# A change to a kernel

A Trainium2 kernel in raw Bass. Each change is traced through the code before it is run; then its result is given, and at the end why.

## The inputs

From the reference program:

~~~python
D_MODEL = 1024
BATCH = 1
SEQ = 512
DEPTH = 2
CHUNK = 64
N_EVEN = (DEPTH + 1) // 2
N_ODD = DEPTH // 2
EPS = 1e-6
NEG_INF = -1e30
A_WIDTH = 512
A_GROUPS = 8
CONV_W = 3
B_HEADS = 8
B_KV_HEADS = 2
B_HEAD_DIM = 64
WINDOW = 128
WINDOW_CHUNKS = WINDOW // CHUNK
GMLP_CHUNK = 128
C_WIDTH = 512
C_GROUPS = 8
MLA_HEADS = 8
Q_LORA = 384
KV_LORA = 256
NOPE_DIM = 64
ROPE_DIM = 32
V_DIM = 64
ROPE_THETA = 10000.0
Q_BLOCK = 128
FF_HIDDEN = -(-(8 * D_MODEL) // (3 * 256)) * 256
E_IN = 3 * A_WIDTH + (B_HEADS + 2 * B_KV_HEADS) * B_HEAD_DIM
E_MIX = A_WIDTH + B_HEADS * B_HEAD_DIM
E_SPLITS = [A_WIDTH, 2 * A_WIDTH, 3 * A_WIDTH,
            3 * A_WIDTH + B_HEADS * B_HEAD_DIM,
            3 * A_WIDTH + (B_HEADS + B_KV_HEADS) * B_HEAD_DIM]
O_IN = 2 * C_WIDTH + Q_LORA + KV_LORA + ROPE_DIM
O_MIX = C_WIDTH + MLA_HEADS * V_DIM
O_SPLITS = [C_WIDTH, 2 * C_WIDTH, 2 * C_WIDTH + Q_LORA, 2 * C_WIDTH + Q_LORA + KV_LORA]
_drawn_inputs = setup_inputs
def setup_inputs(seed: int = 0) -> dict:
    key = jax.random.key(seed)
    keys = jax.random.split(key, 24)
    counter = [0]
    def nxt():
        k = keys[counter[0]]
        counter[0] += 1
        return k
    def nrm(shape, scale):
        return scale * jax.random.normal(nxt(), shape, jnp.float32)
    def gain(shape):
        return 1.0 + 0.05 * jax.random.normal(nxt(), shape, jnp.float32)
    return {
        'x': nrm((BATCH, SEQ, D_MODEL), 1.0),
        'mix_norm': gain((DEPTH, D_MODEL)),
        'ffn_norm': gain((DEPTH, D_MODEL)),
        'w_ffn_in': nrm((DEPTH, D_MODEL, 2 * FF_HIDDEN), D_MODEL ** -0.5),
        'w_ffn_out': nrm((DEPTH, FF_HIDDEN, D_MODEL), FF_HIDDEN ** -0.5),
        'e_w_in': nrm((N_EVEN, D_MODEL, E_IN), D_MODEL ** -0.5),
        'e_conv': nrm((N_EVEN, CONV_W, A_WIDTH), CONV_W ** -0.5),
        'e_q_gain': gain((N_EVEN, B_HEAD_DIM)),
        'e_k_gain': gain((N_EVEN, B_HEAD_DIM)),
        'e_sinks': nrm((N_EVEN, B_HEADS), 1.0),
        'e_out_gain': gain((N_EVEN, E_MIX)),
        'e_w_out': nrm((N_EVEN, E_MIX, D_MODEL), E_MIX ** -0.5),
        'o_w_in': nrm((N_ODD, D_MODEL, O_IN), D_MODEL ** -0.5),
        'o_spatial': nrm((N_ODD, C_GROUPS, GMLP_CHUNK, GMLP_CHUNK), GMLP_CHUNK ** -0.5),
        'o_spatial_bias': 1.0 + nrm((N_ODD, C_GROUPS, GMLP_CHUNK), 0.1),
        'o_v_gain': gain((N_ODD, C_WIDTH)),
        'o_q_a_gain': gain((N_ODD, Q_LORA)),
        'o_kv_a_gain': gain((N_ODD, KV_LORA)),
        'o_w_uq': nrm((N_ODD, Q_LORA, MLA_HEADS * (NOPE_DIM + ROPE_DIM)), Q_LORA ** -0.5),
        'o_w_ukv': nrm((N_ODD, KV_LORA, MLA_HEADS * (NOPE_DIM + V_DIM)), KV_LORA ** -0.5),
        'o_q_gain': gain((N_ODD, NOPE_DIM + ROPE_DIM)),
        'o_k_gain': gain((N_ODD, NOPE_DIM + ROPE_DIM)),
        'o_out_gain': gain((N_ODD, O_MIX)),
        'o_w_out': nrm((N_ODD, O_MIX, D_MODEL), O_MIX ** -0.5),
    }
def setup_inputs(seed=0):
    import zlib
    import numpy as np
    out = dict(_drawn_inputs(seed))
    spreads = {}
    factors = {'o_v_gain': 4.391, 'o_q_a_gain': 3.913, 'o_q_gain': 3.8, 'o_k_gain': 4.626}
    for name, (base, spread) in spreads.items():
        noise = np.random.default_rng([zlib.crc32(name.encode()), seed]).standard_normal(out[name].shape)
        drawn = base * np.exp(spread * noise) if base else spread * noise
        out[name] = jnp.asarray(drawn.astype(out[name].dtype))
    for name, factor in factors.items():
        out[name] = (out[name] * factor).astype(out[name].dtype)
    return out
~~~

## The kernel

This version passes the check below. Parts that the changes do not touch are left out, as marked.

~~~python
from contextlib import ExitStack
import numpy as np
import concourse.bass as bass
from concourse import mybir
F32 = mybir.dt.float32
F32R = mybir.dt.float32r
BF16 = mybir.dt.bfloat16
ACT = mybir.ActivationFunctionType
ALU = mybir.AluOpType
AX = mybir.AxisListType.X
P = 128
S = 512
# ... lines 13 to 17 left out
EPS = 1e-6
HEADS = 8
QT = S // P
E_SCALE = 64 ** -0.5
O_SCALE = 96 ** -0.5
# ... lines 23 to 34 left out
TO_ROW_SCALE = (M_MIX0, M_FFN0, M_MIX1, M_FFN1)
G_FFN0, G_MIX1, G_FFN1, G_EA, G_EB, G_CONV, G_OOUT = 0, 8, 16, 24, 28, 32, 44
G_CQ, G_CKV, G_V, G_EQ, G_EK, G_OQE, G_OQO, G_OK, G_KR = 52, 55, 57, 61, 62, 63, 64, 65, 66
N_GAINS = 67
# ... lines 39 to 68 left out
def program(nc, x, mix_norm, ffn_norm, w_ffn_in, w_ffn_out, e_w_in, e_conv, e_q_gain, e_k_gain,
# ... lines 70 to 76 left out
    def at(name, shape, dt, offset):
        return nc.alloc_sbuf_tensor_at(name, shape, dt, offset=offset)
# ... lines 79 to 86 left out
    h_at = place[0]
# ... lines 88 to 101 left out
    eps_col = sb("eps_col", [P, 1])
# ... lines 103 to 107 left out
    row_scale = sb("row_scale", [P, S])
    acc = sb("acc", [P, S])
    temp_at = place[0]
    sq = sb("sq", [P, 2, S])
    y0 = sb("y0", [P, 2, S])
    rs = sb("rs", [P, 2, S])
    ffn_t = at("ffn_t", [P, 4, S], F32, temp_at)
    R = place[0]
    K = 1024
# ... lines 117 to 120 left out
    e_sc = at("e_sc", [P, 2, HEADS, 256], F32, R)
    yb_hi = at("yb_hi", [P, 4, S], F32R, R)
    yb_lo = at("yb_lo", [P, 4, S], F32R, R + 8 * K)
    alibi = at("alibi", [P, HEADS, 256], F32, R + 16 * K)
    e_pT = at("e_pT", [P, 4, S], F32, R + 24 * K)
    e_q = at("e_q", [P, 4, S], F32, R + 32 * K)
    e_k = at("e_k", [P, S], F32, R + 40 * K)
    e_vT = at("e_vT", [P, S], F32, R + 42 * K)
    e_v = at("e_v", [P, QT, P], F32, R + 44 * K)
    conv_h = at("conv_h", [P, 4, S], F32, R + 46 * K)
    conv_y = at("conv_y", [P, 4, S], F32, R + 54 * K)
    yb = at("yb", [P, 4, S], F32, R + 62 * K)
    ya_hi = at("ya_hi", [P, 4, S], F32R, R + 70 * K)
    ya_lo = at("ya_lo", [P, 4, S], F32R, R + 78 * K)
    gain_rows = at("gain_rows", [N_GAINS, P], F32, R + 86 * K)
    o_q = at("o_q", [P, HEADS, S], F32, R)
    yd_hi = at("yd_hi", [P, 4, S], F32R, R)
    yd_lo = at("yd_lo", [P, 4, S], F32R, R + 8 * K)
    o_k = at("o_k", [P, HEADS, S], F32, R + 16 * K)
# ... lines 140 to 146 stand in the diff
    kr = at("kr", [P, 2, S], F32, R + 52 * K)
    yc = at("yc", [P, 4, S], F32, R + 50 * K)
    o_pT = at("o_pT", [P, 2, 3, S], F32, h_at)
    k_sq = at("k_sq", [P, 2, S], F32, h_at + 12 * K)
    cq_hi = at("cq_hi", [P, 3, S], F32R, R + 56 * K)
    cq_lo = at("cq_lo", [P, 3, S], F32R, R + 62 * K)
    ckv = at("ckv", [P, 2, S], F32, R + 68 * K)
    w_spT = at("w_spT", [P, HEADS, P], F32, R + 68 * K)
    yd = at("yd", [P, 4, S], F32, R + 64 * K)
    v_c = at("v_c", [P, QT, S], F32, R + 72 * K)
    ckv_hi = at("ckv_hi", [P, 2, S], F32R, R + 80 * K)
    ckv_lo = at("ckv_lo", [P, 2, S], F32R, R + 84 * K)
    yc_hi = at("yc_hi", [P, 4, S], F32R, R + 72 * K)
    yc_lo = at("yc_lo", [P, 4, S], F32R, R + 80 * K)
    ps = ctx.enter_context(nc.psum_tensor("ps", [P, 8, S], F32))
    def sem(name):
        return ctx.enter_context(nc.semaphore(name))
# ... lines 164 to 184 left out
    h_summed = sem("h_summed")
    gains_turned = sem("gains_turned")
    gains_ready = sem("gains_ready")
    sums_ready = sem("sums_ready")
    rs_first = sem("rs_first")
    rs_square = sem("rs_square")
    rs_step = sem("rs_step")
    rs_ready = sem("rs_ready")
    rs_used = sem("rs_used")
# ... lines 194 to 272 left out
    cv_normed = sem("cv_normed")
    oq_squared = sem("oq_squared")
    oq_turned = sem("oq_turned")
    keys_done = sem("keys_done")
    ok_squared = sem("ok_squared")
    ok_gained = sem("ok_gained")
    ok_normed = sem("ok_normed")
    ov_act = sem("ov_act")
    ov_dve = sem("ov_dve")
    gates_mixed = sem("gates_mixed")
    gates_ready = sem("gates_ready")
# ... lines 284 to 287 left out
    yc_summed = sem("yc_summed")
    yc_normed = sem("yc_normed")
    yc_hi_ready = sem("yc_hi_ready")
    yc_lo_ready = sem("yc_lo_ready")
# ... lines 292 to 300 left out
    d_out = sem("d_out")
    yd_squared = sem("yd_squared")
    yd_summed = sem("yd_summed")
# ... lines 304 to 307 left out
    res_copied = sem("res_copied")
    out_summed = sem("out_summed")
    out_dve = sem("out_dve")
# ... lines 311 to 316 stand in the diff
        queue.dma_start(x_tok[:, :, c], x[0].rearrange("(t p) c -> p t c", p=P)[:, :, c]).then_inc(x_loaded[i], 16)
    @block.sync
    def _(sp):
# ... lines 320 to 324 left out
        def wide(n, w, rows, c0, cols):
            free(n)
            dst = raw[:, n % 2, 0:2 * cols].rearrange("p (k n) -> p k n", k=2)
            src = w[rows:rows + 256, c0:c0 + cols].rearrange("(k p) n -> p k n", p=P)
            sp.dma_start(dst, src).then_inc(raw_landed[n % 2], 16)
# ... lines 330 to 342 left out
        sp.dma_start(alibi[:, :, :], c_alibi.rearrange("p (h k) -> p h k", h=HEADS)).then_inc(alibi_loaded, 16)
# ... lines 344 to 397 left out
        for n in range(O_UQ[0], O_UKV):
# ... lines 399 to 403 left out
            dst = raw[:, n % 2, 0:768].rearrange("p (k n) -> p k n", k=3)
            src = o_w_uq[0].rearrange("(k p) n -> p k n", p=P)
            he, ho = 96 * 2 * j, 96 * (2 * j + 1)
            sp.dma_start(dst[:, :, 0:96], src[:, :, he:he + 96]).then_inc(raw_landed[n % 2], 16)
            sp.dma_start(dst[:, :, 128:160], src[:, :, ho + 64:ho + 96]).then_inc(raw_landed[n % 2], 16)
            sp.dma_start(dst[:, :, 192:256], src[:, :, ho:ho + 64]).then_inc(raw_landed[n % 2], 16)
# ... lines 410 to 423 left out
    def _(pool):
# ... lines 425 to 431 left out
        def row(dst, src):
            pool.dma_start(dst, src).then_inc(gain_rows_loaded, 16)
# ... lines 434 to 460 left out
        pool.dma_start(sinks[:, :], e_sinks[0:1, :].broadcast_to([P, HEADS])).then_inc(sinks_loaded, 16)
# ... lines 462 to 465 left out
        for j in range(4):
            pool.wait_ge(conv_in_scaled, j + 1)
            pool.tensor_tensor(conv_h[:, j, :], conv_h[:, j, :], row_scale[:, :], ALU.mult).then_inc(conv_in_ready, 1)
        for j in range(4):
            pool.wait_ge(conv_tap_c, j + 1)
            pool.tensor_tensor(conv_y[:, j, :], conv_y[:, j, :], row_scale[:, :], ALU.mult).then_inc(conv_y_scaled, 1)
        def scale_silus(layer):
            with pool.Fori(0, NG_FF // 2) as i:
                for t in range(4):
                    pool.wait_ge(silu_done, 22 * layer + t + 1 + 4 * i)
                    pool.tensor_tensor(ffn_t[:, t, :], ffn_t[:, t, :], row_scale[:, :], ALU.mult).then_inc(silu_scaled, 1)
            for t in range(2):
                pool.wait_ge(silu_done, 22 * layer + 20 + t + 1)
                pool.tensor_tensor(ffn_t[:, t, :], ffn_t[:, t, :], row_scale[:, :], ALU.mult).then_inc(silu_scaled, 1)
# ... lines 480 to 505 left out
        for n, h in enumerate((0, 2, 4, 6, 1, 3, 5, 7)):
# ... lines 507 to 509 left out
            pool.tensor_copy(o_k[a:a + 64, h, :], kr[a:a + 64, 1, :]).then_inc(kr_copied, 1)
        pool.wait_ge(kr_copied, HEADS)
        uq_swap(2)
        uq_swap(3)
        for h in range(HEADS):
            m = M_OQ + h
            pool.wait_ge(rs_ready, m + 1)
            pool.tensor_tensor(o_q[:, h, :], o_q[:, h, :], rs[:, m % 2, :], ALU.mult).then_inc(rs_used, 1)
        pool.wait_ge(rs_used, used_before(M_OQ + 7))
        for p in range(4):
# ... lines 520 to 526 stand in the diff
    def g_col(i, a=0, b=P):
        return gains[a:b, i:i + 1]
    def h_gain(rnd, ft):
        return mix0_gain[:, ft:ft + 1] if rnd == 0 else g_col({1: G_FFN0, 2: G_MIX1, 3: G_FFN1}[rnd] + ft)
    V_BANKS = ((0, 1), (3, 4))
    def k_square(p):
        return (sq, k_sq)[p // 2][:, p % 2, :]
    SCORE_ORDER = (3, 2, 0, 1)
    def p_cols(i):
        c0 = P * (i * (i + 1) // 2)
        return slice(c0, c0 + P * (i + 1))
    def q_sq(h):
        return sq[:, h % 2, :] if h % 4 < 2 else sq_more[:, h % 2, :]
# ... lines 540 to 543 left out
    def _(act):
# ... lines 545 to 549 left out
        def hi(n, shift=0, count=None):
# ... lines 551 to 555 left out
            else:
                act.wait_ge(raw_landed[n % 2], count)
# ... lines 558 to 562 left out
            for dst, src in pairs:
                ins = act.activation(dst, src, ACT.Copy)
            ins.then_inc(hi_done, 1)
        def through(p):
            while nxt[0] <= min(p + LEAD, N_LOADS - 1):
                hi(nxt[0])
                nxt[0] += 1
        def exp_table():
            act.activation(spare[:, :], eps_col[:, :], ACT.Exp)
        def rms_table():
            act.activation(spare[:, :], eps_col[:, :], ACT.Abs_reciprocal_sqrt)
        def h_high(rnd, ft):
            act.wait_ge(x_ready, 8 * rnd + ft + 1)
            act.activation(h_hi[:, ft, :], xT[:, ft, :], ACT.Copy, scale=h_gain(rnd, ft)).then_inc(h_hi_ready, 1)
        def h_square(rnd, ft):
            f = 8 * rnd + ft
            if ft >= 2:
                act.wait_ge(h_summed, f - 1)
            act.activation(sq[:, ft % 2, :], xT[:, ft, :], ACT.Square).then_inc(h_squared, 1)
        def fin(rnd, ft):
            h_high(rnd, ft)
# ... lines 584 to 597 stand in the diff
        act.wait_ge(mix0_loaded, 16)
        h_high(0, 0)
        h_high(0, 1)
# ... lines 601 to 603 left out
        for ft in range(2, DT):
# ... lines 605 to 609 left out
        through(3)
        for j in range(4):
            act.wait_ge(e_q_scaled, j + 1)
# ... lines 613 to 619 stand in the diff
        act.activation(sq[:, 0, :], e_k[:, :], ACT.Square).then_inc(e_k_squared, 1)
        rms(M_EQ, ps[:, 6, :], 1)
        rms(M_EQ + 1, ps[:, 7, :], 1)
# ... lines 623 to 629 left out
        def e_exp(i):
            lo, o = (128 if i == 0 else 0), 8 * (i % 2)
            if i == 0:
                exp_table()
            act.wait_ge(a_neg_max, i + 1)
            act.wait_ge(a_sink_diff, i + 1)
            for h in range(HEADS):
                act.activation(e_sc[:, i % 2, h, lo:], e_sc[:, i % 2, h, lo:], ACT.Exp,
                               bias=tiny[:, o + 1, h:h + 1],
                               accum_out=tiny[:, o + 3, h:h + 1]).then_inc(a_exp_done, 1)
            act.activation(tiny[:, o + 4, :], tiny[:, o + 2, :], ACT.Exp).then_inc(a_sink_exp, 1)
# ... lines 641 to 662 left out
        for j in range(4):
            act.wait_ge(conv_h_ready, j + 1)
            act.activation(conv_y[:, j, :], conv_h[:, j, :], ACT.Copy, scale=g_col(G_CONV + 8 + j)).then_inc(conv_tap_a, 1)
# ... lines 666 to 673 left out
        for j0 in (0, 2):
# ... lines 675 to 677 left out
            for j in (j0, j0 + 1):
# ... lines 679 to 681 left out
                act.activation(sq[:, j % 2, :], conv_y[:, j, :], ACT.Square).then_inc(ya_squared, 1)
# ... lines 683 to 695 left out
        def ffn(layer, bank0):
# ... lines 697 to 701 left out
            def group(t0, dst, shift):
# ... lines 703 to 706 left out
                for t in range(2):
                    act.wait_ge(hidden_ready, 1 + c + t0 + t + 1 + shift)
                    act.activation(dst[:, t, :], ffn_t[:, (t0 + t) % 4, :], ACT.Copy).then_inc(hidden_hi, 1)
# ... lines 710 to 727 left out
        for ft in range(4):
            fin(2, ft)
        through(FFN_OUT[0] + 21)
        for ft in range(4, 8):
# ... lines 732 to 741 left out
        for j in range(3):
# ... lines 743 to 745 left out
            act.activation(sq[:, j % 2, :], cq[:, j, :], ACT.Square).then_inc(cq_squared, 1)
# ... lines 747 to 752 left out
        for j in range(2):
            act.wait_ge(ckv_scaled, j + 1)
            act.activation(sq[:, j, :], ckv[:, j, :], ACT.Square).then_inc(ckv_squared, 1)
        act.wait_ge(ckv_scaled, 3)
        act.wait_ge(ckv_summed, 2)
        act.activation(sq[:, 0, :], kr[:, 0, :], ACT.Square).then_inc(ckv_squared, 1)
# ... lines 759 to 773 left out
        for t in range(QT):
            act.activation(v_c[:, t, :], ps[:, t, :], ACT.Gelu_apprx_tanh, scale=tiny[:, 6, t:t + 1]).then_inc(cv_ready, 1)
        def q_squares(j, b0):
            act.wait_ge(load_used, O_UQ[j] + 1)
            for i in range(2):
                h = 2 * j + i
                if h >= 4:
                    act.wait_ge(sums_ready, M_OQ + h - 3)
                elif h >= 2:
                    act.wait_ge(spatial_turned, 2)
                act.activation(q_sq(h), ps[:, b0 + i, :], ACT.Square).then_inc(oq_squared, 1)
# ... lines 785 to 794 left out
        for t in range(QT):
# ... lines 796 to 798 left out
            act.activation(kr[:, 0, :], v_c[:, t, :], ACT.Square, accum_out=tiny[:, 7, t:t + 1]).then_inc(cv_squared, 1)
# ... lines 800 to 803 left out
        act.activation(tiny[:, 13, 0:4], tiny[:, 8, 0:4], ACT.Square, scale=float((0.5 / 512) ** 0.5)
# ... lines 805 to 816 left out
        def key_squares(half):
            act.wait_ge(keys_done, half + 1)
            act.wait_ge(sums_ready, M_OK)
            for j in range(2):
                act.activation(k_square(2 * half + j), ps[:, 4 + 2 * half + j, :], ACT.Square).then_inc(ok_squared, 1)
        def value_copy(half):
            act.wait_ge(load_used, O_UKV + half + 1)
            act.activation(o_v[:, 0:2, 256 * half:256 * half + 256],
                           ps[:, V_BANKS[half][0], :].rearrange("p (t c) -> p t c", t=2), ACT.Copy).then_inc(ov_act, 1)
        key_squares(0)
# ... lines 827 to 839 stand in the diff
                act.wait_ge(sums_ready, M_OK + 4)
            else:
                act.wait_ge(yc_summed, j - 1)
# ... lines 843 to 850 stand in the diff
            for n, i in enumerate(SCORE_ORDER):
                if n:
                    act.wait_ge(d_neg_max, QT * h + (1, 3, 3, 4)[n])
                act.activation(o_p[:, h % 2, p_cols(i)], score(i), ACT.Exp,
                               bias=tiny[:, o + 1, i:i + 1],
                               accum_out=tiny[:, o + 2, i:i + 1]).then_inc(d_exp_done, 1)
        def o_out(j):
            act.wait_ge(d_values, j + 1)
            act.activation(yd[:, j, :], ps[:, 7, :], ACT.Copy).then_inc(d_out, 1)
            act.wait_ge(d_out, j + 1)
            if j >= 2:
# ... lines 862 to 867 stand in the diff
                o_exp(h + 1)
            if h and h % 2 == 0:
                o_out(h // 2 - 1)
            act.wait_ge(d_probs_turned, h + 1)
            if h >= 2:
# ... lines 873 to 883 stand in the diff
            if h == 6:
                rms_table()
# ... lines 886 to 902 left out
    def _(dve):
        TT, STT, TS, TC = dve.tensor_tensor, dve.scalar_tensor_tensor, dve.tensor_scalar, dve.tensor_copy
        nxt = [0]
        def lo(n, shift=0):
# ... lines 907 to 910 left out
            for dst, src, high in parts:
                ins = TT(dst, src, high, ALU.subtract)
            ins.then_inc(lo_done, 1)
        def through(p):
            while nxt[0] <= min(p + LEAD, N_LOADS - 1):
                lo(nxt[0])
                nxt[0] += 1
        def low(dst, src, high, done):
            TT(dst, src, high.bitcast(F32), ALU.subtract).then_inc(done, 1)
# ... lines 920 to 922 left out
        def h_low(rnd, ft):
            f = 8 * rnd + ft
            dve.wait_ge(h_hi_ready, f + 1)
            STT(out=h_lo[:, ft, :], in0=xT[:, ft, :], scalar=h_gain(rnd, ft), in1=h_hi[:, ft, :].bitcast(F32),
# ... lines 927 to 960 stand in the diff
                for j in two:
                    STT(out=tiles[:, j, :], in0=tiles[:, j, :], scalar=g_col(gain0 + j), in1=r,
                        op0=ALU.mult, op1=ALU.mult).then_inc(done, 1)
                for j in two:
                    dve.wait_ge(high_done, j + 1)
                    low(low_[:, j, :], tiles[:, j, :], high[:, j, :], low_done)
                if j0 == 0 and between:
                    between()
            dve.sem_inc(rs_used, 1)
        dve.sem_inc(hidden_ready, 1)
        dve.wait_ge(small_loaded, 16)
        def x_copy(ft):
            dve.wait_ge(x_turned, ft + 1)
            TC(xT[:, ft, :], ps[:, ft, :]).then_inc(x_ready, 1)
        for ft in range(4):
# ... lines 976 to 982 left out
        for ft in range(2, DT):
# ... lines 984 to 992 left out
        for j in range(4):
            TT(e_q[:, j, :], ps[:, j, :], row_scale[:, :], ALU.mult).then_inc(e_q_scaled, 1)
        through(5)
        dve.wait_ge(load_used, E_KV + 2)
        TT(e_k[:, :], ps[:, 4, :], row_scale[:, :], ALU.mult).then_inc(e_k_scaled, 1)
        TT(e_vT[:, :], ps[:, 5, :], row_scale[:, :], ALU.mult).then_inc(e_v_scaled, 1)
# ... lines 999 to 1005 stand in the diff
        e_norm(M_EQ + 2, 6, e_q[:, 2, :], G_EQ)
        e_norm(M_EQ + 3, 7, e_q[:, 3, :], G_EQ)
# ... lines 1008 to 1011 left out
        def e_max(i):
# ... lines 1013 to 1023 left out
            TT(tiny[:, o, :], tiny[:, o, :], sinks[:, :], ALU.max).then_inc(a_max, 1)
            dve.wait_ge(a_max, i + 1)
            TS(tiny[:, o + 1, :], tiny[:, o, :], -1.0, None, ALU.mult).then_inc(a_neg_max, 1)
            TT(tiny[:, o + 2, :], sinks[:, :], tiny[:, o, :], ALU.subtract).then_inc(a_sink_diff, 1)
        def scale_and_bias(dst, scores, penalty):
            STT(out=dst, in0=scores, scalar=E_SCALE, in1=penalty, op0=ALU.mult, op1=ALU.add).then_inc(a_biased, 1)
        def e_prob(i):
            lo_, o = (128 if i == 0 else 0), 8 * (i % 2)
            dve.wait_ge(a_sink_exp, i + 1)
            TT(tiny[:, o + 5, :], tiny[:, o + 3, :], tiny[:, o + 4, :], ALU.add).then_inc(a_denominator, 1)
# ... lines 1034 to 1039 left out
        def e_pt(i):
            dve.wait_ge(a_probs_turned, i + 1)
            dve.wait_ge(a_values, i)
            for b in range(4):
                TC(e_pT[:, b, :], ps[:, 4 + b, :]).then_inc(a_pT_dve, 1)
# ... lines 1045 to 1051 left out
        for j in range(4):
            TT(conv_h[:, j, :], ps[:, j, :], row_scale[:, :], ALU.mult).then_inc(conv_in_scaled, 1)
# ... lines 1054 to 1059 left out
        dve.wait_ge(sums_ready, M_MIX0 + 1)
# ... lines 1061 to 1066 left out
        for j in range(4):
            dve.wait_ge(conv_in_ready, j + 1)
            TT(conv_h[:, j, :], ps[:, j, :], conv_h[:, j, :], ALU.mult).then_inc(conv_h_ready, 1)
# ... lines 1070 to 1072 left out
        for j in range(4):
            dve.wait_ge(conv_tap_a, j + 1)
            STT(out=conv_y[:, j, 1:], in0=conv_h[:, j, 0:S - 1], scalar=g_col(G_CONV + 4 + j), in1=conv_y[:, j, 1:],
                op0=ALU.mult, op1=ALU.add).then_inc(conv_tap_b, 1)
# ... lines 1077 to 1079 left out
        for j in range(4):
            dve.wait_ge(conv_tap_b, j + 1)
            STT(out=conv_y[:, j, 2:], in0=conv_h[:, j, 0:S - 2], scalar=g_col(G_CONV + j), in1=conv_y[:, j, 2:],
                op0=ALU.mult, op1=ALU.add).then_inc(conv_tap_c, 1)
# ... lines 1084 to 1089 left out
        def ya_tiles():
            dve.wait_ge(load_used, E_AB + 4)
            for j in range(4):
                dve.wait_ge(conv_y_scaled, j + 1)
                TT(conv_y[:, j, :], ps[:, j, :], conv_y[:, j, :], ALU.mult).then_inc(ya_ready, 1)
# ... lines 1095 to 1100 left out
        def add_x(rnd, last_load, ft0, bank0):
            dve.wait_ge(load_used, last_load + 1)
            for j in range(4):
                TT(xT[:, ft0 + j, :], ps[:, bank0 + j, :], xT[:, ft0 + j, :], ALU.add).then_inc(x_ready, 1)
# ... lines 1105 to 1113 left out
        def ffn(layer, bank0):
# ... lines 1115 to 1119 left out
            def group(t0, b0, load, dst_hi, dst_lo, shift, load_shift):
# ... lines 1121 to 1123 left out
                for t in range(2):
                    b = (t0 + t) % 4
                    dve.wait_ge(silu_scaled, c + t0 + t + 1 + shift)
                    TT(ffn_t[:, b, :], ps[:, b0 + 2 + t, :], ffn_t[:, b, :], ALU.mult).then_inc(hidden_ready, 1)
# ... lines 1128 to 1155 left out
        STT(out=tiny[:, 5, 0:4], in0=ps[:, 5, 0:4], scalar=D * EPS, in1=tiny[:, 5, 0:4], op0=ALU.add, op1=ALU.mult
            ).then_inc(tok_step, 1)
        dve.wait_ge(tok_step, 1)
        STT(out=tiny[:, 6, 0:4], in0=tiny[:, 5, 0:4], scalar=1.5, in1=tiny[:, 0, 0:4], op0=ALU.subtract, op1=ALU.mult,
            reverse0=True).then_inc(tok_scale, 1)
        through(O_CQ + 3)
        dve.wait_ge(load_used, O_CQ + 4)
        for j in range(3):
            TT(cq[:, j, :], ps[:, j, :], row_scale[:, :], ALU.mult).then_inc(cq_scaled, 1)
# ... lines 1165 to 1170 left out
        for j in range(2):
            TT(ckv[:, j, :], ps[:, 4 + j, :], row_scale[:, :], ALU.mult).then_inc(ckv_scaled, 1)
        TT(kr[:, 0, :], ps[:, 6, :], row_scale[:, :], ALU.mult).then_inc(ckv_scaled, 1)
# ... lines 1174 to 1179 left out
        STT(out=kr[:, 0, :], in0=kr[:, 0, :], scalar=g_col(G_KR), in1=r, op0=ALU.mult, op1=ALU.mult).then_inc(kr_normed, 1)
        dve.wait_ge(kr_normed, 1)
        dve.sem_inc(rs_used, 1)
        TT(kr[:, 0, :], kr[:, 0, :], tables[:, TAB_KEY:TAB_KEY + S], ALU.mult).then_inc(kr_terms, 1)
        through(O_CV + 2)
        dve.wait_ge(kr_added, 1)
        TC(kr[:, 1, :], ps[:, 5, :]).then_inc(kr_rotated, 1)
# ... lines 1187 to 1207 left out
        TS(tiny[:, 7, 0:4], tiny[:, 7, 0:4], 512 * EPS, None, ALU.add).then_inc(cv_step, 1)
        dve.wait_ge(cv_step, 1)
        TT(tiny[:, 13, 0:4], tiny[:, 7, 0:4], tiny[:, 13, 0:4], ALU.mult).then_inc(cv_step, 1)
        dve.wait_ge(cv_step, 2)
        STT(out=tiny[:, 15, 0:4], in0=tiny[:, 13, 0:4], scalar=1.5, in1=tiny[:, 8, 0:4], op0=ALU.subtract, op1=ALU.mult,
            reverse0=True).then_inc(cv_scale, 1)
        dve.wait_ge(cv_scale, 1)
        for t in range(QT):
            TS(v_c[:, t, :], v_c[:, t, :], tiny[:, 15, t:t + 1], None, ALU.mult).then_inc(cv_normed, 1)
# ... lines 1217 to 1221 left out
        for j in range(4):
            TT(u_c[:, j, :], ps[:, j, :], row_scale[:, :], ALU.mult).then_inc(u_scaled, 1)
        def key_gains(half):
            for j in range(2):
                dve.wait_ge(ok_squared, 2 * half + j + 1)
                TS(k_pairs[half][:, j, :], ps[:, 4 + 2 * half + j, :], g_col(G_OK), None, ALU.mult).then_inc(ok_gained, 1)
        def value_copy(half):
# ... lines 1229 to 1236 stand in the diff
        key_gains(1)
        through(111)
        dve.wait_ge(gate_bias_loaded, 32)
        dve.wait_ge(gates_mixed, 1)
        dve.wait_ge(kr_copied, HEADS)
        for j in range(4):
# ... lines 1243 to 1253 stand in the diff
                dve.wait_ge(d_scores, QT * h + (1, 3, 3, 4)[n])
                dve.tensor_reduce(tiny[:, o + 1, i:i + 1], score(i), AX, ALU.max, negate=True).then_inc(d_neg_max, 1)
        def o_prob(h):
            o = 8 * (h % 2)
            dve.wait_ge(d_exp_done, QT * (h + 1))
            dve.reciprocal(tiny[:, o + 3, 0:4], tiny[:, o + 2, 0:4]).then_inc(d_inverse, 1)
            dve.wait_ge(d_inverse, h + 1)
            for i in range(QT):
                p = o_p[:, h % 2, p_cols(i)]
# ... lines 1263 to 1322 stand in the diff
        r = rms(M_OD, ps[:, 7, :], 512)
        normed(yd, G_OOUT + 4, r, 4, yd_normed, yd_hi, yd_lo, yd_hi_ready, yd_lo_ready)
        residual(3, O_OUT, 0)
# ... lines 1326 to 1329 left out
        for t in range(QT):
            TT(out_tok[:, t, 0:512], ps[:, 4 + t, :], out_tok[:, t, 0:512], ALU.add).then_inc(out_dve, 1)
        through(N_LOADS - 1)
        dve.wait_ge(res_copied, 8)
        for t in range(QT):
            dve.wait_ge(out_summed, t + 1)
            TT(out_tok[:, t, 512:1024], ps[:, t, :], out_tok[:, t, 512:1024], ALU.add).then_inc(out_dve, 1)
    @block.tensor
    def _(pe):
        MM = pe.matmul
        def product(dst, st_hi, st_lo, mv_hi, mv_lo, start, stop):
            MM(dst, st_hi, mv_hi, start=start, stop=False)
            MM(dst, st_hi, mv_lo, start=False, stop=False)
            return MM(dst, st_lo, mv_hi, start=False, stop=stop)
# ... lines 1344 to 1362 left out
        def mean(m, bank, weights, src):
            MM(ps[:, bank, :], weights, src, start=True, stop=True).then_inc(sums_ready, 1)
        pe.wait_ge(small_loaded, 16)
        for ft in range(DT):
# ... lines 1367 to 1371 left out
        def e_load(n, j, count, tiles, b0, per=2, extra=None):
            if n < E_Q + 4:
                pe.wait_ge(h_lo_ready, per * (j + 1))
            load(n, tiles, range(per * j, per * j + per), H, range(b0, b0 + count), j == 0, j == DT // per - 1, extra=extra)
        pe.wait_ge(x_ready, 4)
        for j in range(4):
            e_load(E_Q + j, j, 4, plain(512, 4), 0)
            if j == 2:
                pe.wait_ge(h_summed, 8)
                pe.wait_ge(x_ready, 8)
                mean(M_MIX0, 4, ones, acc[:, :])
        pe.wait_ge(rs_step, M_MIX0 + 1)
        e_load(E_KV, 0, 2, plain(256, 2), 4, 4)
        pe.wait_ge(gain_rows_loaded, 16 * GAIN_DMAS)
        pe.transpose(ps[:, 7, 0:N_GAINS], gain_rows[:, :], ident[0:N_GAINS, 0:N_GAINS]).then_inc(gains_turned, 1)
        e_load(E_KV + 1, 1, 2, plain(256, 2), 4, 4)
# ... lines 1388 to 1394 stand in the diff
        e_load(E_AIN, 0, 4, plain(512, 4), 0)
        pe.wait_ge(e_q_squared, 4)
        pe.wait_ge(rs_step, M_EQ + 1)
        mean(M_EQ + 2, 6, mean64, yb[:, 2, :])
        pe.wait_ge(rs_step, M_EQ + 2)
# ... lines 1400 to 1403 left out
        mean(M_EK, 4, mean64, sq[:, 0, :])
# ... lines 1405 to 1420 left out
        def e_turn(i):
            pe.wait_ge(a_probs, HEADS * (i + 1))
# ... lines 1423 to 1444 left out
        pe.wait_ge(rs_used, 5)
# ... lines 1446 to 1484 left out
        def ea_read(kk, t):
            if (kk, t) == (0, 3):
                pe.wait_ge(rs_step, M_EA + 1)
        pe.wait_ge(rs_step, M_EB + 1)
# ... lines 1489 to 1599 left out
        pe.wait_ge(rs_step, M_KR + 1)
# ... lines 1601 to 1608 left out
        pe.wait_ge(rs_step, M_OQ + 2)
        q_load(2, 4)
        pe.wait_ge(rs_step, M_OQ + 4)
# ... lines 1612 to 1615 left out
        def key_tiles(half):
            n = O_UKV + half
            ready(n)
            pe.wait_ge(rs_step, M_OQ + 6 + 2 * half)
# ... lines 1620 to 1625 left out
        def value_tiles(half):
# ... lines 1627 to 1630 left out
            else:
                pe.wait_ge(gates_ready, 4)
                pe.wait_ge(rs_step, M_OK + 1)
# ... lines 1634 to 1689 left out
        pe.wait_ge(kr_copied, HEADS)
# ... lines 1691 to 1693 left out
        pe.wait_ge(rs_used, used_before(M_OK))
        o_scores(1)
        pe.wait_ge(rs_step, M_OK + 3)
        pe.wait_ge(ov_act, 2)
        pe.wait_ge(ov_dve, 2)
        for h in range(HEADS - 1):
            if 0 < h:
                if h % 2 == 0:
                    pe.wait_ge(rs_used, used_before(M_OK + h // 2))
                else:
# ... lines 1704 to 1712 stand in the diff
        def od_tail(j, part):
            if (j, part) == (0, 0):
                o_turn(7)
            if (j, part) == (0, 1):
                o_values(3)
            if (j, part) == (1, 1):
                pe.wait_ge(yd_summed, 4)
                mean(M_OD, 7, ones, acc[:, :])
        def od_read(kk, t):
            if (kk, t) == (0, 3):
                pe.wait_ge(rs_step, M_OD + 1)
        pe.wait_ge(rs_step, M_OC + 1)
        pe.wait_ge(d_exp_done, QT * HEADS)
        out_loads(O_OUT, 0, (yc_hi, yc_lo), yc_lo_ready, True, od_tail)
        out_loads(O_OUT + 2, 4, (yc_hi, yc_lo), yc_lo_ready, True, before=od_read)
# ... lines 1728 to 1813 left out
~~~

## The check

Each version is built for the chip and then run in the instruction-level simulator with its race detector on. The run must end, and the outputs must be finite and agree with the reference within bounds. A version can fail by a data race, a semaphore race, a deadlock, NaN or inf, wrong values, a read of memory that it has not written, or a refusal by the build. The simulator fills memory that was never written with NaN and refuses most reads of bytes that still belong to an earlier tile. The race detector takes semaphore waits and drains, with what follows from them, as order. Queue order serves between TensorE's matmuls and transposes, except in the row-tile case below; on another engine it does not order a compute instruction's write after an earlier compute instruction's read, whatever the distance. It also counts as data races, when nothing orders them, two engines on one PSUM bank and 32-partition quadrant, reads included; two matmuls from different row tiles of one tiling mode into one bank and quadrant; and two Pool instructions in which different Q7 cores both read or both write the same 16 partitions, the cores being counted from each operand's start partition. A wait on an engine's compute instruction covers its earlier compute instructions. Most reads of SBUF or PSUM bytes last written under another tensor's name are refused, padding included.

## Change 1, to the kernel above

~~~diff
--- before.py
+++ after.py
@@ -140,7 +140,9 @@
     o_v = at("o_v", [P, QT, S], F32, R + 32 * K)
     o_p = at("o_p", [P, 2, 1280], F32, R + 40 * K)
     cq = at("cq", [P, 3, S], F32, R + 40 * K)
-    k_pairs = (at("k_pair_a", [P, 2, S], F32, R + 45 * K), at("k_pair_b", [P, 2, S], F32, h_at + 16 * K))
+    k_pairs = (at("k_pair_a", [P, 2, S], F32, h_at + 28 * K), at("k_pair_b", [P, 2, S], F32, h_at + 16 * K))
+    y0_k = at("y0_k", [P, 2, S], F32, h_at + 20 * K)
+    rs_k = at("rs_k", [P, 2, S], F32, h_at + 24 * K)
     sq_more = at("sq_more", [P, 2, S], F32, R + 48 * K)
     u_c = at("u_c", [P, 4, S], F32, R + 60 * K)
     w_sp = at("w_sp", [P, HEADS, P], F32, R + 48 * K)
@@ -311,6 +313,10 @@
     out_stored = sem("out_stored")
     def used_before(m):
         return sum(1 for i in range(m + 1) if i not in TO_ROW_SCALE)
+    def y0_of(m):
+        return y0_k[:, m - M_OK - 2, :] if m in (M_OK + 2, M_OK + 3) else y0[:, m % 2, :]
+    def rs_of(m):
+        return rs_k[:, m - M_OK - 2, :] if m in (M_OK + 2, M_OK + 3) else rs[:, m % 2, :]
     block = ctx.enter_context(nc.Block())
     def x_quarter(queue, i):
         c = slice(256 * i, 256 * i + 256)
@@ -520,7 +526,7 @@
             m = M_OK + p
             pool.wait_ge(rs_ready, m + 1)
             pool.wait_ge(ok_normed, p + 1)
-            pool.tensor_tensor(o_k[64:128, 2 * p + 1, :], k_pairs[p // 2][64:128, p % 2, :], rs[64:128, m % 2, :], ALU.mult
+            pool.tensor_tensor(o_k[64:128, 2 * p + 1, :], k_pairs[p // 2][64:128, p % 2, :], rs_of(m)[64:128, :], ALU.mult
                                ).then_inc(rs_used, 1)
         pool.wait_ge(rs_used, used_before(M_OK + 3))
         scale_silus(1)
@@ -584,14 +590,15 @@
             h_square(rnd, ft)
         def rms(m, src, n):
             act.wait_ge(sums_ready, m + 1)
-            if m >= 2:
+            own = m in (M_OK + 2, M_OK + 3)
+            if m >= 2 and not own:
                 act.wait_ge(rs_ready, m - 1)
-            act.activation(y0[:, m % 2, :], src, ACT.Abs_reciprocal_sqrt, bias=eps_col[:, :], scale=1.0 / n
+            act.activation(y0_of(m), src, ACT.Abs_reciprocal_sqrt, bias=eps_col[:, :], scale=1.0 / n
                            ).then_inc(rs_first, 1)
-            if m >= 2 and used_before(m - 2):
+            if m >= 2 and used_before(m - 2) and not own:
                 act.wait_ge(rs_used, used_before(m - 2))
             act.wait_ge(rs_first, m + 1)
-            act.activation(rs[:, m % 2, :], y0[:, m % 2, :], ACT.Square, scale=float((0.5 / n) ** 0.5)
+            act.activation(rs_of(m), y0_of(m), ACT.Square, scale=float((0.5 / n) ** 0.5)
                            ).then_inc(rs_square, 1)
         act.wait_ge(columns_set, 1)
         rms_table()
@@ -613,7 +620,8 @@
             act.activation(yb[:, j, :], e_q[:, j, :], ACT.Square).then_inc(e_q_squared, 1)
         through(4)
         act.wait_ge(gains_turned, 1)
-        for c, scale in ((slice(0, G_OQE), 1.0), (slice(G_OQE, G_OQO + 1), O_SCALE), (slice(G_OQO + 1, N_GAINS), 1.0)):
+        for c, scale in ((slice(0, G_OOUT), 1.0), (slice(G_OOUT, G_OOUT + 4), 512 ** 0.5), (slice(G_OOUT + 4, G_OQE), 1.0),
+                         (slice(G_OQE, G_OQO + 1), O_SCALE), (slice(G_OQO + 1, N_GAINS), 1.0)):
             act.activation(gains[:, c], ps[:, 7, c], ACT.Copy, scale=scale).then_inc(gains_ready, 1)
         through(5)
         act.wait_ge(e_k_scaled, 1)
@@ -827,13 +835,10 @@
         key_squares(1)
         rms_table()
         through(111)
-        rms(M_OK, ps[:, 4, :], 1)
-        rms(M_OK + 1, ps[:, 5, :], 1)
+        for p in range(4):
+            rms(M_OK + p, ps[:, 4 + p, :], 1)
+        exp_table()
         value_copy(0)
-        rms(M_OK + 2, ps[:, 6, :], 1)
-        rms(M_OK + 3, ps[:, 7, :], 1)
-        exp_table()
-        value_copy(1)
         def yc_square(j):
             act.wait_ge(yc_ready, j + 1)
             if j < 2:
@@ -843,8 +848,6 @@
             act.activation(sq[:, j % 2, :], yc[:, j, :], ACT.Square).then_inc(yc_squared, 1)
         def o_exp(h):
             o = 8 * (h % 2)
-            if h == 1:
-                act.wait_ge(rs_used, used_before(M_OK + 1))
             if h >= 2:
                 act.wait_ge(d_probs_turned, h - 1)
             act.wait_ge(d_neg_max, QT * h + 1)
@@ -862,6 +865,7 @@
                 act.wait_ge(yd_summed, j - 1)
             act.activation(sq[:, j % 2, :], yd[:, j, :], ACT.Square).then_inc(yd_squared, 1)
         o_exp(0)
+        value_copy(1)
         o_exp(1)
         for h in range(HEADS):
             if 1 <= h < HEADS - 1:
@@ -873,11 +877,11 @@
                 act.wait_ge(d_values, h // 2)
             act.activation(o_pT[:, h % 2, 0, :], ps[:, 4, :], ACT.Copy).then_inc(d_pT_act, 1)
             act.activation(o_pT[:, h % 2, 2, 0:256], ps[:, 6, 0:256], ACT.Copy).then_inc(d_pT_act, 1)
-            if h < 2:
-                yc_square(2 * h)
-                yc_square(2 * h + 1)
-            if h == 2:
-                rms(M_OC, ps[:, 3, :], 512)
+            for j in ((0, 1), (2,), (3,))[h] if h < 3 else ():
+                yc_square(j)
+            if h == 3:
+                act.wait_ge(rs_first, M_OC + 1)
+                act.activation(rs_of(M_OC), y0_of(M_OC), ACT.Square, scale=float(0.5 ** 0.5)).then_inc(rs_square, 1)
             if 3 <= h < 7:
                 act.wait_ge(yc_normed, h - 2)
                 act.activation(yc_hi[:, h - 3, :], yc[:, h - 3, :], ACT.Copy).then_inc(yc_hi_ready, 1)
@@ -927,34 +931,38 @@
                 op0=ALU.mult, op1=ALU.subtract).then_inc(h_lo_ready, 1)
         def h_sum(rnd, ft):
             f = 8 * rnd + ft
+            if ft == 0:
+                return
             dve.wait_ge(h_squared, f + 1)
-            if ft == 0:
+            if ft == 1:
                 if rnd:
                     dve.wait_ge(sums_ready, (M_MIX0, M_EA, M_FFN0, M_OD)[rnd] + 1)
-                TC(acc[:, :], sq[:, 0, :]).then_inc(h_summed, 1)
+                TT(acc[:, :], sq[:, 0, :], sq[:, 1, :], ALU.add).then_inc(h_summed, 2)
             else:
                 dve.wait_ge(h_summed, f)
                 TT(acc[:, :], acc[:, :], sq[:, ft % 2, :], ALU.add).then_inc(h_summed, 1)
         def sum_squares(squared, summed, count, read_by):
-            for j in range(count):
+            for j in range(1, count):
                 dve.wait_ge(squared, j + 1)
-                if j == 0:
+                if j == 1:
                     dve.wait_ge(sums_ready, read_by + 1)
-                    TC(acc[:, :], sq[:, 0, :]).then_inc(summed, 1)
+                    TT(acc[:, :], sq[:, 0, :], sq[:, 1, :], ALU.add).then_inc(summed, 2)
                 else:
                     dve.wait_ge(summed, j)
                     TT(acc[:, :], acc[:, :], sq[:, j % 2, :], ALU.add).then_inc(summed, 1)
         def rms(m, src, n):
-            b = m % 2
+            rms_step(m, src, n)
+            return rms_end(m)
+        def rms_step(m, src, n):
             dve.wait_ge(rs_square, m + 1)
-            STT(out=rs[:, b, :], in0=src, scalar=n * EPS, in1=rs[:, b, :], op0=ALU.add, op1=ALU.mult
-                ).then_inc(rs_step, 1)
+            STT(out=rs_of(m), in0=src, scalar=n * EPS, in1=rs_of(m), op0=ALU.add, op1=ALU.mult).then_inc(rs_step, 1)
+        def rms_end(m):
             dve.wait_ge(rs_step, m + 1)
-            dst = row_scale[:, :] if m in TO_ROW_SCALE else rs[:, b, :]
-            STT(out=dst, in0=rs[:, b, :], scalar=1.5, in1=y0[:, b, :], op0=ALU.subtract, op1=ALU.mult, reverse0=True
+            dst = row_scale[:, :] if m in TO_ROW_SCALE else rs_of(m)
+            STT(out=dst, in0=rs_of(m), scalar=1.5, in1=y0_of(m), op0=ALU.subtract, op1=ALU.mult, reverse0=True
                 ).then_inc(rs_ready, 1)
             dve.wait_ge(rs_ready, m + 1)
-            return rs[:, b, :]
+            return rs_of(m)
         def normed(tiles, gain0, r, count, done, high, low_, high_done, low_done, between=None):
             for j0 in range(0, count, 2):
                 two = range(j0, min(j0 + 2, count))
@@ -999,7 +1007,7 @@
         def e_norm(m, bank, tile, gain):
             r = rms(m, ps[:, bank, :], 1)
             STT(out=tile, in0=tile, scalar=g_col(gain), in1=r, op0=ALU.mult, op1=ALU.mult).then_inc(rs_used, 1)
-        dve.wait_ge(gains_ready, 3)
+        dve.wait_ge(gains_ready, 5)
         e_norm(M_EQ, 6, e_q[:, 0, :], G_EQ)
         e_norm(M_EQ + 1, 7, e_q[:, 1, :], G_EQ)
         through(6)
@@ -1229,8 +1237,10 @@
             dve.wait_ge(load_used, O_UKV + half + 1)
             TC(o_v[:, 2:4, 256 * half:256 * half + 256], ps[:, V_BANKS[half][1], :].rearrange("p (t c) -> p t c", t=2)
                ).then_inc(ov_dve, 1)
+        def k_step(p):
+            rms_step(M_OK + p, ps[:, 4 + p, :], 1)
         def k_norm(p):
-            r = rms(M_OK + p, ps[:, 4 + p, :], 1)
+            r = rms_end(M_OK + p)
             dve.wait_ge(ok_gained, p + 1)
             TT(o_k[0:64, 2 * p, :], k_pairs[p // 2][0:64, p % 2, :], r[0:64, :], ALU.mult).then_inc(ok_normed, 1)
         key_gains(0)
@@ -1243,11 +1253,12 @@
             STT(out=yc[:, j, :].rearrange("p (n i) -> p n i", n=QT), in0=ps[:, j, :].rearrange("p (n i) -> p n i", n=QT),
                 scalar=g_col(G_V + j), in1=gate_bias[:, j:j + 1, :].broadcast_to([P, QT, P]),
                 op0=ALU.mult, op1=ALU.add).then_inc(gates_ready, 1)
+        k_step(0)
         k_norm(0)
+        k_step(1)
+        value_copy(0)
         k_norm(1)
-        value_copy(0)
-        k_norm(2)
-        value_copy(1)
+        k_step(2)
         def o_max(h):
             o = 8 * (h % 2)
             for n, i in enumerate(SCORE_ORDER):
@@ -1263,60 +1274,88 @@
                 TS(p, p, tiny[:, o + 3, i:i + 1], None, ALU.mult).then_inc(d_probs, 1)
         def yd_sum(j):
             dve.wait_ge(yd_squared, j + 1)
-            if j:
+            if j == 1:
+                dve.wait_ge(sums_ready, M_OC + 1)
+                TT(acc[:, :], sq[:, 0, :], sq[:, 1, :], ALU.add).then_inc(yd_summed, 2)
+            else:
                 dve.wait_ge(yd_summed, j)
                 TT(acc[:, :], acc[:, :], sq[:, j % 2, :], ALU.add).then_inc(yd_summed, 1)
-            else:
-                dve.wait_ge(sums_ready, M_OC + 1)
-                TC(acc[:, :], sq[:, 0, :]).then_inc(yd_summed, 1)
         def yc_gate(j):
             dve.wait_ge(gates_ready, j + 1)
             dve.wait_ge(u_ready, j + 1)
             TT(yc[:, j, :], yc[:, j, :], u_c[:, j, :], ALU.mult).then_inc(yc_ready, 1)
         def yc_sum(j):
             dve.wait_ge(yc_squared, j + 1)
-            if j == 0:
+            if j == 1:
                 dve.wait_ge(sums_ready, M_CKV + 1)
-                TC(acc[:, :], sq[:, 0, :]).then_inc(yc_summed, 1)
+                TT(acc[:, :], sq[:, 0, :], sq[:, 1, :], ALU.add).then_inc(yc_summed, 2)
             else:
                 dve.wait_ge(yc_summed, j)
                 TT(acc[:, :], acc[:, :], sq[:, j % 2, :], ALU.add).then_inc(yc_summed, 1)
-        o_max(0)
-        yc_gate(0)
-        yc_gate(1)
-        o_prob(0)
-        o_max(1)
-        yc_gate(2)
-        yc_gate(3)
-        k_norm(3)
-        for h in range(HEADS):
-            if h:
-                o_prob(h)
-            if 1 <= h < HEADS - 1:
-                o_max(h + 1)
+        def o_pt(h):
             dve.wait_ge(d_probs_turned, h + 1)
             if h >= 2:
                 dve.wait_ge(d_values, h // 2)
             TC(o_pT[:, h % 2, 1, :], ps[:, 5, :]).then_inc(d_pT_dve, 1)
-            if h < 2:
-                yc_sum(2 * h)
-                yc_sum(2 * h + 1)
-            if h == 3:
-                dve.wait_ge(rs_used, used_before(M_OK + 3))
-                r_c = rms(M_OC, ps[:, 3, :], 512)
-            if 3 <= h < 7:
-                STT(out=yc[:, h - 3, :], in0=yc[:, h - 3, :], scalar=g_col(G_OOUT + h - 3), in1=r_c,
-                    op0=ALU.mult, op1=ALU.mult).then_inc(yc_normed, 1)
-            if 4 <= h:
-                dve.wait_ge(yc_hi_ready, h - 3)
-                low(yc_lo[:, h - 4, :], yc[:, h - 4, :], yc_hi[:, h - 4, :], yc_lo_ready)
-            if h >= 3 and h % 2:
-                yd_sum(h // 2 - 1)
-            if h == 6:
-                through(112)
-            if h == 7:
-                dve.wait_ge(yc_normed, 4)
-                dve.sem_inc(rs_used, 1)
+        def yc_norm(j):
+            STT(out=yc[:, j, :], in0=yc[:, j, :], scalar=g_col(G_OOUT + j), in1=rs_of(M_OC),
+                op0=ALU.mult, op1=ALU.mult).then_inc(yc_normed, 1)
+        def yc_low(j):
+            dve.wait_ge(yc_hi_ready, j + 1)
+            low(yc_lo[:, j, :], yc[:, j, :], yc_hi[:, j, :], yc_lo_ready)
+        o_max(0)
+        yc_gate(0)
+        value_copy(1)
+        yc_gate(1)
+        o_prob(0)
+        o_max(1)
+        k_norm(2)
+        o_pt(0)
+        o_prob(1)
+        o_max(2)
+        yc_gate(2)
+        o_pt(1)
+        k_step(3)
+        yc_sum(1)
+        o_prob(2)
+        o_max(3)
+        yc_gate(3)
+        k_norm(3)
+        yc_sum(2)
+        o_pt(2)
+        yc_sum(3)
+        o_prob(3)
+        o_max(4)
+        dve.wait_ge(rs_used, used_before(M_OK + 1))
+        dve.wait_ge(sums_ready, M_OC + 1)
+        TS(y0_of(M_OC), ps[:, 3, :], 512 * EPS, -0.5, ALU.add, ALU.mult).then_inc(rs_first, 1)
+        o_pt(3)
+        rms_step(M_OC, ps[:, 3, :], 512)
+        rms_end(M_OC)
+        yc_norm(0)
+        o_prob(4)
+        o_max(5)
+        o_pt(4)
+        yc_norm(1)
+        yc_low(0)
+        o_prob(5)
+        o_max(6)
+        o_pt(5)
+        yc_norm(2)
+        yc_low(1)
+        yd_sum(1)
+        o_prob(6)
+        o_max(7)
+        o_prob(7)
+        o_pt(6)
+        yc_norm(3)
+        dve.wait_ge(yc_normed, 4)
+        dve.sem_inc(rs_used, 1)
+        yc_low(2)
+        yc_low(3)
+        o_pt(7)
+        yd_sum(2)
+        through(112)
         through(113)
         yd_sum(3)
         through(O_OUT)
@@ -1388,7 +1427,7 @@
         pe.wait_ge(means_loaded, 16)
         pe.wait_ge(e_q_squared, 1)
         mean(M_EQ, 6, mean64, yb[:, 0, :])
-        pe.wait_ge(gains_ready, 3)
+        pe.wait_ge(gains_ready, 5)
         pe.wait_ge(e_q_squared, 2)
         mean(M_EQ + 1, 7, mean64, yb[:, 1, :])
         pe.wait_ge(e_q_scaled, 4)
@@ -1704,9 +1743,10 @@
                     pe.wait_ge(ok_normed, (h + 1) // 2 + 1)
                 o_scores(h + 1)
             if h == 2:
+                pe.wait_ge(rs_step, M_OK + 4)
+            if h == 3:
                 pe.wait_ge(yc_summed, 4)
                 mean(M_OC, 3, ones, acc[:, :])
-                pe.wait_ge(rs_step, M_OK + 4)
             if h and h % 2 == 0:
                 o_values(h // 2 - 1)
             o_turn(h)
~~~

### Trace

1. The hunks, in order.
   - Buffers: `k_pairs[0]` moves to `h_at + 28 * K`. New `y0_k` and `rs_k` sit at `h_at + 20 * K` and `h_at + 24 * K`.
   - `y0_of`, `rs_of`: norms M_OK+2 and M_OK+3 get their own tiles. Pool's key multiply and ACT's `rms` follow.
   - Gains: five slices instead of three, with G_OOUT..+3 scaled by `512 ** 0.5`. Two `gains_ready` waits become 5.
   - ACT: four key norms in a row, `value_copy(1)` after `o_exp(0)`, `yc_square` spread over heads 0, 1, 2. The M_OC Square waits for a DVE-made `y0`.
   - DVE: sums start with one add of `sq[0]` and `sq[1]`, incrementing by 2. `rms` is split, and the head loop is written out with new places for `yc_sum`, `k_step` and `yd_sum`.
   - PE: the `yc_summed` wait and `mean(M_OC, 3, ...)` move from h=2 to h=3. h=2 keeps the `rs_step, M_OK + 4` wait.

2. Space under `h_at`. `o_pT` is 2·3·512·4 = 12 KiB (0–12), `k_sq` 12–16, `k_pair_b` 16–20, `y0_k` 20–24, `rs_k` 24–28, `k_pair_a` 28–32. These do not overlap, and h_hi plus h_lo (8 × 2 KiB each) would span 32 KiB. Writers precede readers under the new names: ACT writes `y0_of(m)` then `rs_of(m)`, and DVE waits `rs_square`.

3. Gain slices: 0–44, 44–48, 48–63, 63–65, 65–67 cover all 67 columns with 5 increments. The two printed waits use 5. Other waits on `gains_ready` may be in left-out lines.

4. Does the increment of 2 break the counts? `h_sum` at ft=1 gives 2, and ft=2 waits `h_summed` 2. ACT at ft=2 waits `f - 1` = 1, which 2 satisfies only after both squares were read. `sum_squares` and `yc_sum` count alike and end at 4. The counts hold.

5. Does the new DVE order deadlock at the first heads?
   - `k_step(0..2)` need ACT's four norms, which now come before any value copy. PE's `rs_step, M_OK + 3` is then met by `k_step(2)`.
   - PE's `ov_act` 2 needs `value_copy(1)` after `o_exp(0)`, which needs only `o_max(0)`.
   - PE's h=1 wait `ok_normed` 2 is met by `k_norm(1)`, h=3's wait for 3 by `k_norm(2)` before `o_pt(0)`, and h=5's wait for 4 by `k_norm(3)`.
   - `rs_step` M_OK+4 at h=2 comes from `k_step(3)` after `o_pt(1)`, which needs only `o_turn(1)`.

   No cycle shows in the printed lines.

6. `rs_first` now has two incrementers. ACT's last key increment is followed by ACT's own wait and `rs_square`. DVE reads that through `k_step` before its M_OC increment, and ACT waits `M_OC + 1` before any later norm. The increments are ordered.

7. What did the removed PE wait at h=2 protect? Before, PE at h=2 waited `yc_summed` 4 and then issued `o_values(0)`. ACT's `o_out(0)` opens with `act.wait_ge(d_values, j + 1)`, so it came after all four `yc_sum` calls. That matters because `o_out` ends with `act.activation(sq[:, j % 2, :], yd[:, j, :], ACT.Square)`. For j=0 it writes `sq[:, 0, :]`, and its `yd_summed` wait applies only under `if j >= 2`.

8. The same trip in the new code.
   - ACT at h=1 runs `yc_square(2)`, which writes `sq[:, 0, :]` and brings `yc_squared` to 3.
   - ACT at h=2 runs `o_exp(3)` and then `o_out(0)`, which overwrites `sq[:, 0, :]`.
   - DVE reads that tile in `yc_sum(2)`, `TT(acc, acc, sq[:, j % 2, :], ALU.add)`, placed after `o_prob(2)`, `o_max(3)`, `yc_gate(3)`, `k_norm(3)`.

   What must ACT have waited for by then? `o_exp(3)` needs `d_probs_turned` 2 and `d_neg_max` up to 16, the end of `o_max(3)`. Those cover DVE only up to `o_max(3)`, before `yc_sum(2)`.

9. Could `d_values` 1 cover it? At PE h=2 the printed order is `o_scores(3)`, the wait for `rs_step` M_OK+4, `o_values(0)`, then `o_turn(2)`. `k_step(3)` precedes even `yc_sum(1)`. `o_values` is left out, but the probabilities it needs are those of heads 0 and 1, whose DVE copies `o_pt(0)` and `o_pt(1)` also precede `yc_sum(2)`. `o_pt(2)` needs `o_turn(2)`, which is behind `o_values(0)`, so it cannot be the link. The `yc_summed` 4 wait is now at h=3, behind `o_values(0)`. Pool's inputs end at `k_norm(3)`, also earlier. No printed wait orders ACT's write after DVE's read. If ACT gets ahead, the gate's sum of squares takes a head-output square instead. The Trainium skill's overview says engines run in parallel and synchronize only through semaphores, so this pair is a data race.

10. The other tile: `yc_square(3)` writes `sq[1]` at h=2 after `yc_summed` 2, and `o_out(1)` at h=4 follows ACT's wait on `rs_first, M_OC + 1`. DVE issues that increment after `yc_sum(3)`. This tile closes.

11. The new M_OC start: `TS(y0_of(M_OC), ps[:, 3, :], 512 * EPS, -0.5, ALU.add, ALU.mult)`. With S the sum of squares plus 512·EPS, this writes −S/2. ACT then forms 0.5·y0², DVE multiplies by S, and the end gives (1.5 − 0.5·S·y0²)·y0. That is a Newton step for S^-0.5 and needs a start near S^-0.5, matching the gain factor 512^0.5. A start of −S/2 is far from that over 512 channels: at S = 100 it is −50 where 0.1 is wanted, and the step gives about 6·10⁶. This yields wrong values.

12. Weighing. Two faults stand: the unordered overwrite of `sq[:, 0, :]` at head 2, and the linear start for the M_OC root. The race detector meets the first during the run, on any schedule, because no wait links the pair. The wrong values would show only later. The expected first failure is a data race between ACT's `o_out(0)` and DVE's `yc_sum(2)`.

Verdict before the run: it fails with a data race (chance of passing: 2 in 100).

### Result

The version failed with a data race.

~~~text
RaceCondition: Single-core race (core 0)
WRITE(sq_69) without proper synchronization with prior op READ(sq_69) which is DVE instruction #541, but this WRITE is only synchronized with DVE instructions through #537.
Prior Instruction I-2906 : DVE TensorTensor wait:S[yc_summed]>=2 out=[dt.float32@acc_68_set:[[512, 128], [1, 512]]] in=[dt.float32@acc_68_set:[[512, 128], [1, 512]], dt.float32@sq_69_set:[[1024, 128], [1, 512]]] op=AluOpType.add  update:S[yc_summed]++1
Current Instruction I-1573 : ACT Activation wait:S[d_out]>=1 out=[dt.float32@sq_69_set:[[1024, 128], [1, 512]]] in=[dt.float32@yd_113_set:[[2048, 128], [1, 512]], 0, 1, 0] func=ActivationFunctionType.Square  update:S[yd_squared]++1
~~~

## Trying a fix

Steps 8 and 9 found it: the Square of `o_out(0)` (I-1573) overwrites `sq[:, 0, :]`, ordered through DVE #537; `yc_sum(2)` (I-2906) reads it at #541. ACT must wait for `yc_summed` 3. Step 11's start is mended too: -0.5 must be an exponent.

~~~diff
--- before.py
+++ after.py
@@ -864,4 +864,6 @@
             if j >= 2:
                 act.wait_ge(yd_summed, j - 1)
+            else:
+                act.wait_ge(yc_summed, j + 3)
             act.activation(sq[:, j % 2, :], yd[:, j, :], ACT.Square).then_inc(yd_squared, 1)
         o_exp(0)
@@ -1329,5 +1331,5 @@
         dve.wait_ge(rs_used, used_before(M_OK + 1))
         dve.wait_ge(sums_ready, M_OC + 1)
-        TS(y0_of(M_OC), ps[:, 3, :], 512 * EPS, -0.5, ALU.add, ALU.mult).then_inc(rs_first, 1)
+        TS(y0_of(M_OC), ps[:, 3, :], 512 * EPS, -0.5, ALU.add, ALU.pow).then_inc(rs_first, 1)
         o_pt(3)
         rms_step(M_OC, ps[:, 3, :], 512)
~~~

`yc_sum(2)` needs only `yc_square(2)` of h=1 and work ahead of `o_out(0)`, so the wait for 3 ends without a cycle; the wait for 4 follows `yc_sum(3)`. The power start makes the Newton step return S^-0.5, matching the gain factor. Risks are whether the build takes the power operator, and the later place of `through(112)`, behind `o_pt(7)`, whose load lead is left out. Passing is more likely than not. Chance of passing: 80 in 100.

The patched version was refused by the build.

~~~text
DOES NOT COMPILE: (TensorScalarPtr: I-2932)Source Kernel "kernel:"File "kernel.py",line 1333 [INTERNAL_ERROR] [NCC_IXCG864] ISA check failed
 6# 0x000055E3D8F9E59B in bin/walrus_driver
[cut]
~~~

### A second try, on top of the first

The build refused the first try before the run, so its `sq` wait is untested. The message, cut at its end, names TensorScalarPtr I-2932 at line 1333. Counting from the hunk head 1274, plus the two lines of the first patch, that is the TS of the M_OC start: the power operator there fails the ISA check. The diagnosis of the start holds: with a product it gives -S/2 where about S^-0.5 is wanted. A repair must supply a real root. ACT has it in Abs_reciprocal_sqrt, through `rms(M_OC, ps[:, 3, :], 512)`, which also writes the Square that DVE awaits and makes the `rs_first` increment. That start carries the mean's 1/512 already, so the gain factor 512 ** 0.5 must become 1.0. Both DVE waits stay.

~~~diff
--- before.py
+++ after.py
@@ -621,5 +621,5 @@
         through(4)
         act.wait_ge(gains_turned, 1)
-        for c, scale in ((slice(0, G_OOUT), 1.0), (slice(G_OOUT, G_OOUT + 4), 512 ** 0.5), (slice(G_OOUT + 4, G_OQE), 1.0),
+        for c, scale in ((slice(0, G_OOUT), 1.0), (slice(G_OOUT, G_OOUT + 4), 1.0), (slice(G_OOUT + 4, G_OQE), 1.0),
                          (slice(G_OQE, G_OQO + 1), O_SCALE), (slice(G_OQO + 1, N_GAINS), 1.0)):
             act.activation(gains[:, c], ps[:, 7, c], ACT.Copy, scale=scale).then_inc(gains_ready, 1)
@@ -883,6 +883,5 @@
                 yc_square(j)
             if h == 3:
-                act.wait_ge(rs_first, M_OC + 1)
-                act.activation(rs_of(M_OC), y0_of(M_OC), ACT.Square, scale=float(0.5 ** 0.5)).then_inc(rs_square, 1)
+                rms(M_OC, ps[:, 3, :], 512)
             if 3 <= h < 7:
                 act.wait_ge(yc_normed, h - 2)
@@ -1331,5 +1330,4 @@
         dve.wait_ge(rs_used, used_before(M_OK + 1))
         dve.wait_ge(sums_ready, M_OC + 1)
-        TS(y0_of(M_OC), ps[:, 3, :], 512 * EPS, -0.5, ALU.add, ALU.pow).then_inc(rs_first, 1)
         o_pt(3)
         rms_step(M_OC, ps[:, 3, :], 512)
~~~

ACT reads bank 3 after `sums_ready` M_OC+1, and DVE follows on `rs_square`. ACT's `rs_ready` and `rs_used` waits cover the earlier users of that `y0` and `rs` half; all are met by `k_norm(2)` and Pool, so no cycle arises. `rs_first` again has one incrementer, and the wait for `yc_summed` 4 still closes `sq[:, 1, :]`. What remains is a fault behind head 3, such as `through(112)` behind `o_pt(7)`. Chance of passing: 84 in 100.

The patched version passed the check.

The run, in the simulator and not on a chip, confirms the `sq` wait and the new M_OC start together; neither was tested alone, and no run showed the linear start's values. The race is cured: `o_out(0)` waits for the last read of its tile. For j=1 the new wait adds nothing, since `rms` already waits for `sums_ready`, behind `yc_summed` 4. Given up are the DVE-made start and the 512 ** 0.5 factor. Moving PE's wait for `yc_summed` 4 back before `o_values(0)` would deadlock in the new order: `yc_sum(3)` follows `o_pt(2)`, which waits for `o_turn(2)`, and that stands behind `o_values(0)`. A wait for 3 there would order the pair without that cycle (not run).

## Why change 1 failed

The deciding rule comes from the check's race detector and from the Trainium skill's architecture overview, which calls unsynced access to the same memory a hazard. Before the change, PE's `yc_summed` wait stood ahead of `o_values(0)` and so held `o_out(0)` back. Now no printed wait does, so a chip could be harmed: the gate's sum would take in a head-output square (not run).

The trace in hindsight. Steps 7 to 9 decided it, by following the moved PE wait to `o_out(0)`; the result confirms the pair and the limit at `o_max(3)`.

Step 5 is false in "need ACT's four norms": `k_step(0..2)` read M_OK to M_OK+2, so they need three. No conclusion depends on it.

Step 9 rested on the left-out body of `o_values`, and the result settles that doubt. Step 4 is too wide in "end at 4": `sum_squares` ends at its `count`, and the printed loops square three `cq` tiles and two `ckv` tiles (the calls are left out). No conclusion depends on it.

Step 11's second fault agrees with the code: at S = 100 the start −50 gives about 6.25·10⁶ where 0.1 is wanted (not run). The patched version does not have it: it drops the linear `TS` and forms the start on ACT by `Abs_reciprocal_sqrt`.

To carry over. When a change moves a wait on one engine to a later place, list every later access, on any engine, that was ordered through it, here the `sq` Square behind `d_values`, and find for each the order that still puts it after the accesses it must follow, here the last read.
